# A change to a kernel

A Trainium2 kernel in raw Bass. Each change is traced through the code before it is run; then its result is given, and at the end why.

## The inputs

From the reference program:

~~~python
D_MODEL = 1024
BATCH = 1
SEQ = 512
DEPTH = 2
D_FF = 2816
N_MOD = 9
SSD_INNER = 1024
SSD_HEADDIM = 64
SSD_HEADS = SSD_INNER // SSD_HEADDIM
SSD_GROUPS = 2
SSD_STATE = 128
SSD_CONV = 5
SSD_CHUNK = 128
CONV_CH = SSD_INNER + 2 * SSD_GROUPS * SSD_STATE
MLA_HEADS = 8
QK_NOPE = 128
QK_ROPE = 64
V_DIM = 128
Q_LORA = 512
KV_LORA = 256
ATTN_WIDTH = MLA_HEADS * V_DIM
Q_BLOCK = 128
ROPE_THETA = 10000.0
IN_SPLITS = (SSD_INNER, CONV_CH, 2 * SSD_HEADS, Q_LORA, KV_LORA + QK_ROPE)
IN_COLS = sum(IN_SPLITS)
MIX_WIDTH = SSD_INNER + ATTN_WIDTH
EPS = 1e-6
kernel_name = 'hybrid_ssd_mla_macaron_encoder'
~~~

The reference program's inputs, by name, type and shape:

~~~text
x: float32 [1, 512, 1024]
c: float32 [1, 1024]
positions: int32 [1, 512]
ada_w: float32 [2, 1024, 9216]
ada_b: float32 [2, 9216]
norm_g: float32 [2, 3, 1024]
ffn_w_gate: float32 [2, 2, 1024, 2816]
ffn_w_up: float32 [2, 2, 1024, 2816]
ffn_w_down: float32 [2, 2, 2816, 1024]
w_in: float32 [2, 1024, 3424]
conv_w: float32 [2, 5, 1536]
conv_b: float32 [2, 1536]
dt_bias: float32 [2, 2, 16]
a_log: float32 [2, 2, 16]
d_skip: float32 [2, 16]
ssd_norm_g: float32 [2, 1024]
q_norm_g: float32 [2, 512]
w_q_b: float32 [2, 512, 1536]
kv_norm_g: float32 [2, 256]
w_kv_b: float32 [2, 256, 2048]
attn_norm_g: float32 [2, 1024]
w_out: float32 [2, 2048, 1024]
final_norm_g: float32 [1024]
~~~

## The kernel

This version passes the check below. Parts that the changes do not touch are left out, as marked.

~~~python
from contextlib import ExitStack
import numpy as np
import concourse.bass as bass
from concourse import mybir
F32 = mybir.dt.float32
F32R = mybir.dt.float32r
I32 = mybir.dt.int32
ACT = mybir.ActivationFunctionType
ALU = mybir.AluOpType
AXX = mybir.AxisListType.X
P = 128
DEPTH = 2
SEQ = 512
DM = 1024
DFF = 2816
KC = DM // P
FC = DFF // P
TC = SEQ // P
HEADS = 16
HD = 64
GRP = 2
# ... lines 22 to 24 left out
MH = 8
NOPE, ROPE, VD = 128, 64, 128
QL, KVL = 512, 256
QC, KVC = QL // P, KVL // P
# ... lines 29 to 32 left out
ITEM = 8 * P
UP_ITEMS = 2 * FC
DN_PER = 3
DN_ITEMS = KC * DN_PER
MX_ITEMS = 1 + CCH + 8 + QC + KVC + 1 + KC + 2 * 5 + KC
# ... lines 38 to 41 left out
I_DT, I_CONV, I_Z = 0, 1, 1 + CCH
I_QA = I_Z + 8
I_KV = I_QA + QC
I_KR = I_KV + KVC
I_OS = I_KR + 1
I_MLA = I_OS + KC
I_OA = I_MLA + 10
# ... lines 49 to 51 left out
P_SG = P_NG + 3 * KC
P_QG = P_SG + KC
P_KG = P_QG + QC
# ... lines 55 to 57 left out
P_AL = P_DB + 2 * HEADS
P_DS = P_AL + 2 * HEADS
# ... lines 60 to 66 stand in the diff
C3 = float(TWO_PI - C1 - C2)
# ... lines 68 to 70 left out
    def __init__(self, sem, per, first=0):
        self.sem, self.per, self.first = sem, per, first
    def at(self, layer, n):
        return layer * self.per + (self.first + n)
class Chain:
    def __init__(self, eng, sig, layer):
        self.eng, self.sig, self.layer, self.n = eng, sig, layer, 0
# ... lines 78 to 81 left out
def build_trunk(nc, xT, cT, pos, invf, consts, params, finalg, w_up, w_dn, w_mx, w_ada, out):
    ctx = ExitStack()
    base = -(-nc.sbuf_base // 32) * 32
    top = [base]
    def at(name, shape, dt, off):
        return nc.alloc_sbuf_tensor_at(name, shape, dt, offset=off)
# ... lines 88 to 96 left out
    hH = sb("h_hi", [P, KC, SEQ], F32R)
    hL = sb("h_lo", [P, KC, SEQ], F32R)
    raw = [sb(f"w_raw{j}", [P, ITEM]) for j in range(2)]
    wH = [sb(f"w_hi{j}", [P, ITEM], F32R) for j in range(2)]
    wL = [sb(f"w_lo{j}", [P, ITEM], F32R) for j in range(2)]
    cst = sb("consts_sb", [P, 5, P])
    triU, triL, ones, ident, perm = (cst[:, i, :] for i in range(5))
    cosT = sb("cosT", [P, SEQ])
    sinT = sb("sinT", [P, SEQ])
    par = sb("par", [P, NPAR])
    fing = sb("fing", [P, KC])
    mod = sb("mod", [P, 3, 3, KC])
# ... lines 109 to 114 stand in the diff
    ada_in = sb("ada_in", [P, 3, DM])
    acc = sb("ada_acc", [P, 3, DM])
    R0 = top[0]
    K = 1024
# ... lines 119 to 122 left out
    sqs = at("sq_sum", [P, SEQ], F32, R0 + 90 * K)
    prod = [ms, rstd]
    sq = at("scaled", [P, KC, SEQ], F32, R0)
    rawq = at("q_kv_raw", [P, 7, SEQ], F32, R0)
    zs = at("silu_z", [P, TC, DM], F32, R0 + 14 * K)
    xtok = at("x_tok", [P, TC, DM], F32, R0 + 30 * K)
    dec = at("decay", [P, 2, HEADS, P], F32, R0 + 46 * K)
    cbuf = at("conv_acc", [P, 2, SEQ], F32, R0 + 46 * K)
    xs = at("x_feat", [P, 2, SEQ], F32, R0 + 50 * K)
    xdt = at("x_dt", [P, 2, DM], F32, R0 + 62 * K)
    xw = at("x_w", [P, DM], F32, R0 + 70 * K)
# ... lines 134 to 140 stand in the diff
    cs3 = at("cs3", [P, 3, P], F32, R0 + 92 * K)
    assert R0 + 94 * K + 512 <= nc.sbuf_usable_end, (R0 + 94 * K + 512, nc.sbuf_usable_end)
    sbk = at("state_b", [P, 3, DM], F32, A0)
# ... lines 144 to 149 stand in the diff
    ofm = at("att_out", [P, MH, SEQ], F32, R0)
    qaH = at("qa_hi", [P, QC, SEQ], F32R, R0 + 16 * K)
    qaL = at("qa_lo", [P, QC, SEQ], F32R, R0 + 24 * K)
    ckH = at("ckv_hi", [P, KVC, SEQ], F32R, R0 + 32 * K)
    ckL = at("ckv_lo", [P, KVC, SEQ], F32R, R0 + 36 * K)
    krH = at("kr_hi", [P, SEQ], F32R, R0 + 40 * K)
    krL = at("kr_lo", [P, SEQ], F32R, R0 + 42 * K)
# ... lines 157 to 160 left out
    qnH = at("qn_hi", [P, 4, SEQ], F32R, R0 + 60 * K)
# ... lines 162 to 168 stand in the diff
    pr = at("probs", [P, 3, SEQ], F32, A0 + 16 * K)
    ms2, rstd2 = pr[:, 0, :], pr[:, 1, :]
    rt = [ms, rstd]
    sm = at("softmax_small", [P, 3, 4], F32, R0 + 92 * K)
    posi = at("pos_i", [P, SEQ], I32, R0)
# ... lines 174 to 179 stand in the diff
        return Signal(ctx.enter_context(nc.semaphore(name)), per, first)
    go = sem("go")
    passed = {e: sem(f"passed_{e}") for e in ("gp", "dve", "pe")}
    w_land = [sem(f"w_land{j}", 16 * NI // 2) for j in range(2)]
# ... lines 184 to 195 stand in the diff
    p_step = sem("prologue_step")
    trig_done = sem("trig_done")
    x_new = sem("x_new", 4 * KC, 2)
    sq_mul = sem("sq_mul", 3 * KC)
    sq_add = sem("sq_added", 3 * KC, KC + 1)
# ... lines 201 to 205 left out
    h_lo = sem("h_lo_done", 3 * KC)
# ... lines 207 to 209 left out
    ff_lo = sem("ff_lo_done", 2 * FC, 2)
# ... lines 211 to 214 left out
    trx = sem("x_transposed", len(TR))
# ... lines 216 to 221 stand in the diff
    cs_mm = sem("cs_mm", 1)
# ... lines 223 to 225 left out
    u_w = sem("xw_done", 6)
    st_mm = sem("state_mm", 6)
    st_up = sem("state_done", 6)
    cb_mm = sem("cb_mm", 1)
    cb_ok = sem("cb_masked_done", 1)
    r_land = [sem(f"rows_land{d}", 16 * TC) for d in range(2)]
    d_dif = sem("dif_done", 2 * TC)
    d_ex = sem("decay_exp", 2 * TC)
    m_ok = sem("m_done", 2 * TC)
    skip_x = sem("skip_x_done", TC)
    x_dt = sem("x_dt_done", 2 * TC)
    yd_mm = sem("ydiag_mm", TC)
    y_raw = sem("y_gated", TC)
    y_sq = sem("y_sq", 2 * TC)
    y_ms = sem("y_ms", TC)
    y_rs = sem("y_rs", TC)
# ... lines 242 to 245 left out
    y_lo = sem("y_lo_done", 2 * TC)
    l_sq = sem("lora_sq_done", 6)
    l_sum = sem("lora_sum", 2)
    l_ms = sem("lora_ms", 2)
    l_rs = sem("lora_rstd", 2)
    l_u = sem("lora_u", 6)
    l_hi = sem("lora_hi", 6)
    l_lo = sem("lora_lo", 6)
    rp_in = sem("rope_in", 5)
    rp_mm = sem("rope_rot", 5)
    rp_out = sem("rope_out", 5)
    rp_hi = sem("rope_hi", 5)
    rp_lo = sem("rope_lo", 5)
# ... lines 259 to 268 left out
    p_tr = sem("probs_T", MH * TC)
    p_hi = sem("pT_hi_done", MH * TC)
    p_lo = sem("pT_lo_done", MH * TC)
# ... lines 272 to 277 stand in the diff
    a_u = sem("att_u", MH)
    a_hi = sem("att_hi", MH)
    a_lo = sem("att_lo", MH)
# ... lines 281 to 288 left out
    def per_head(tile, d, c):
        col = (d * TC + c) * HEADS
        return tile[:, col:col + HEADS].unsqueeze(2).to_broadcast([P, HEADS, HD])
    def heads(t):
        return t.rearrange("p (h n) -> p h n", n=HD)
    @block.sync
# ... lines 295 to 301 stand in the diff
            src = w_ada[bass.ds(group * ADA_Q + (k * 3 + m), 1), :, :]
# ... lines 303 to 311 stand in the diff
                sp.dma_start(fing[:, :], finalg).then_inc(pos_land.sem, 16)
        with sp.Fori(0, DEPTH) as l:
            sp.wait_ge(x_new.sem, x_new.at(l, 0))
# ... lines 315 to 353 left out
        sp.wait_ge(stored.sem, 16)
    @block.gpsimd
    def _(gp):
# ... lines 357 to 362 stand in the diff
                gp.tensor_tensor(wL[slot][:, :], raw[slot][:, :], wH[slot][:, :],
                                 ALU.subtract).then_inc(w_lo.sem, 1)
# ... lines 365 to 368 left out
                gp.sem_inc(passed["gp"].sem, 1)
                gp.memset(acc[:, :, :], 0.0).then_inc(acc_zero.sem, 1)
            def ffn(j, first):
# ... lines 372 to 382 left out
                with gp.Fori(0, DN_ITEMS // 2 - 1) as i:
                    for q in range(2):
                        lo(i * 2 + (first + UP_ITEMS + 2 + q), q)
            ffn(0, 0)
# ... lines 387 to 414 stand in the diff
    @block.scalar
    def _(act):
# ... lines 417 to 422 left out
        with act.Fori(0, DEPTH) as l:
            def wait(sig, n):
                act.wait_ge(sig.sem, sig.at(l, n))
# ... lines 426 to 429 left out
            def root(dst, src, inverse, n, done):
                wait(inverse, n)
                act.activation(dst, src, ACT.Sqrt).then_inc(done.sem, 1)
# ... lines 433 to 458 left out
            def ahead(n):
                while issued[0] <= n:
                    m = FF_ITEMS + issued[0]
                    hi(m, m % 2, m // 2 + 1)
                    issued[0] += 1
            def used(n):
                ahead(n + 1)
# ... lines 466 to 471 stand in the diff
                    if s >= 2:
# ... lines 473 to 500 left out
            def load_rows(c):
                for d in range(2):
                    src = cs_dram[d:d + 1, :, c * P:(c + 1) * P].to_broadcast([P, HEADS, P])
                    act.dma_start(dec[:, d, :, :], src).then_inc(r_land[d].sem, 16)
            def decay_exp(c):
                for d in range(2):
                    wait(d_dif, 2 * c + d + 1)
                    act.activation(dec[:, d, :, :], dec[:, d, :, :], ACT.Exp).then_inc(d_ex.sem, 1)
            load_rows(0)
            for z in range(2):
                used(I_Z + 4 * z + 1)
                used(I_Z + 4 * z + 3)
# ... lines 513 to 556 stand in the diff
                for h in range(4):
                    act.activation(kH[:, h, :], ps[:, h, :], ACT.Copy).then_inc(k_hi.sem, 1)
                used(i0 + 1)
                for t in range(TC):
# ... lines 561 to 567 stand in the diff
                        act.activation(qnH[:, 2 * p + h, :], ps[:, 3 + 2 * p + h, :],
                                       ACT.Copy).then_inc(qn_hi.sem, 1)
                ahead(i0 + 6)
                for s in range(SOFT + 3):
# ... lines 572 to 583 left out
                    if 2 <= s < SOFT + 2:
                        m = n - 2
                        t = m % TC
                        wait(p_tr, m + 1)
# ... lines 588 to 597 stand in the diff
                act.activation(hH[:, c, :], ofm[:, c, :], ACT.Copy).then_inc(a_hi.sem, 1)
            ahead(MX_ITEMS - 1)
# ... lines 600 to 603 left out
    def _(dve):
# ... lines 605 to 608 left out
        def pro(ins):
# ... lines 610 to 632 stand in the diff
                pro(dve.tensor_scalar(ang[:, :], kk[:, :], invs[:, 0:1], None, ALU.mult))
                pro(dve.tensor_scalar(kk[:, :], ang[:, :], 1.0 / TWO_PI, ROUND, ALU.mult, ALU.add))
# ... lines 635 to 646 left out
        with dve.Fori(0, DEPTH) as l:
            do = Chain(dve, v_step, l)
            def wait(sig, n):
                dve.wait_ge(sig.sem, sig.at(l, n))
# ... lines 651 to 660 left out
            def mean(dst, bank, n, done):
                do(dve.tensor_scalar(dst, ps[:, bank, :], 1.0 / n, EPS, ALU.mult, ALU.add))
                dve.reciprocal(dst, dst).then_inc(done.sem, 1)
# ... lines 664 to 667 left out
                def lo(c):
                    wait(h_hi, n * KC + c + 1)
                    dve.scalar_tensor_tensor(hL[:, c, :], sq[:, c, :], mod[:, n, 0, c:c + 1],
                                             hH[:, c, :], ALU.add, ALU.subtract
                                             ).then_inc(h_lo.sem, 1)
# ... lines 673 to 682 left out
            def square(d, n, new):
                src = x[:, bass.ds(d, 1), :].rearrange("p a n -> p (a n)")
                wait(x_new, new)
                wait(sq_add, d + n * KC)
                dve.tensor_tensor(ms[:, :], src, src, ALU.mult).then_inc(sq_mul.sem, 1)
                wait(sq_mul, d + (n * KC + 1))
                dve.tensor_tensor(sqs[:, :], sqs[:, :], ms[:, :], ALU.add).then_inc(sq_add.sem, 1)
# ... lines 690 to 742 left out
            def halves(t):
# ... lines 744 to 752 stand in the diff
                dve.scalar_tensor_tensor(sab, sxr, -1.0, sxr, ALU.mult, ALU.max).then_inc(d_abs.sem, 1)
            def softplus_end():
# ... lines 755 to 765 left out
                for d in range(2):
                    ea = sea[:, d * HEADS:(d + 1) * HEADS].unsqueeze(1).to_broadcast([P, TC, HEADS])
                    last = dve.scalar_tensor_tensor(adv[:, d, :, :], dtv[:, d, :, :], -1.0, ea,
# ... lines 769 to 772 left out
            for s in range(CCH):
                wait(cen, s + 1)
                for k in (0, 1, 3, 4):
                    sh = k - KSZ // 2
                    a, b = max(0, -sh), min(SEQ, SEQ - sh)
                    ins = dve.scalar_tensor_tensor(
# ... lines 779 to 794 left out
            for d in range(2):
                for g in range(GRP):
                    tri = (triL if d else triU).unsqueeze(1).to_broadcast([P, TC, P])
                    ins = dve.tensor_tensor(cbm[:, d, :, g, :],
# ... lines 799 to 806 left out
            def weighted(d, c, n):
                if n:
                    wait(st_mm, n)
                dve.tensor_tensor(heads(xw[:, :]), heads(xtok[:, c, :]), per_head(uu, d, c),
                                  ALU.mult).then_inc(u_w.sem, 1)
            def bank2(b):
                return ps[:, b:b + 2, :].rearrange("p b n -> p (b n)")
            def add_state(dst, src, d, c, n):
                wait(st_mm, n + 1)
                if src is None:
                    dve.tensor_copy(dst, bank2(0)).then_inc(st_up.sem, 1)
                    return
                do(dve.tensor_tensor(heads(dst), heads(src), per_head(cdec, d, c), ALU.mult))
                dve.tensor_tensor(dst, dst, bank2(0), ALU.add).then_inc(st_up.sem, 1)
# ... lines 821 to 823 left out
            def differences(c):
                for d in range(2):
                    wait(r_land[d], 16 * (c + 1))
                    col = (d * TC + c) * HEADS
                    at_s = sxr[:, col:col + HEADS].unsqueeze(2).to_broadcast([P, HEADS, P])
# ... lines 829 to 849 stand in the diff
# ... lines 850 to 859 left out
# ... lines 860 to 871 stand in the diff
                        wait(y_lo, 2 * c + b)
                    gain = par[:, P_SG + 4 * b:P_SG + 4 * b + 4].unsqueeze(2).to_broadcast([P, 4, P])
# ... lines 874 to 877 left out
# ... lines 878 to 910 stand in the diff
                    wait(rp_lo, r)
                do(dve.tensor_tensor(rt[1][:, :], ps[:, 2, :], sinT[:, :], ALU.mult))
                do(dve.tensor_tensor(rt[0][:, :], rt[0][:, :], cosT[:, :], ALU.mult))
                dve.tensor_tensor(rt[0][:, :], rt[0][:, :], rt[1][:, :],
# ... lines 915 to 921 stand in the diff
                    dve.tensor_tensor(kL[:, h, :], ps[:, h, :], kH[:, h, :],
                                      ALU.subtract).then_inc(k_lo.sem, 1)
# ... lines 924 to 958 left out
            wait(a_sum, 1)
            mean(ms[:, :], 6, DM, a_ms)
# ... lines 961 to 967 stand in the diff
        dve.tensor_scalar(ms[:, :], ps[:, 6, :], 1.0 / DM, EPS,
                          ALU.mult, ALU.add).then_inc(p_step.sem, 1)
# ... lines 970 to 976 left out
    def _(pe):
        pe.sem_inc(w_used.sem, 2)
        pe.wait_ge(pos_land.sem, 64)
        def three(dst, aH, aL, bH, bL, first, last):
            pe.matmul(dst, aH, bH, start=first, stop=False)
            pe.matmul(dst, aH, bL, start=False, stop=False)
            return pe.matmul(dst, aL, bH, start=False, stop=last)
        with pe.Fori(0, DEPTH) as l:
            def wait(sig, n):
                pe.wait_ge(sig.sem, sig.at(l, n))
            def mod_vectors(g):
                wait(ada_done, ADA_Q * g)
                for q in range(3 * KC):
                    m, c = divmod(q, KC)
# ... lines 991 to 1002 stand in the diff
                          ).then_inc(n_sum.sem, 1)
            def blocks(dst, slot, n, rhsH, rhsL, k0=0, last=KC, width=P, off=0,
# ... lines 1005 to 1011 stand in the diff
                                k == 0, k == last - 1)
                return end
            def ffn(j, first):
# ... lines 1015 to 1018 left out
                with pe.Fori(0, FC // 2) as i:
                    for s in range(2):
                        for q in range(2):
                            free = sg_done if q == 0 else prod_done
# ... lines 1023 to 1032 stand in the diff
                        s, part = divmod(q, DN_PER)
                        if part == 0:
# ... lines 1035 to 1040 stand in the diff
            f = FF_ITEMS
            def ready(n):
                wait(w_lo, f + n + 1)
# ... lines 1044 to 1057 stand in the diff
                    if s >= 2:
# ... lines 1059 to 1064 stand in the diff
                    wait(csilu, c + 1)
# ... lines 1066 to 1092 left out
            def state(c, n):
                wait(u_w, n + 1)
                for g in range(GRP):
                    last = pe.matmul(ps[:, g, :], btok[:, c, g * NST:(g + 1) * NST],
                                     xw[:, g * SEQ:(g + 1) * SEQ], start=True, stop=True)
                last.then_inc(st_mm.sem, 1)
            wait(cs_cp, 1)
            for z in range(2):
                if z:
                    wait(z_ev, TC)
                for q in range(4):
# ... lines 1104 to 1113 left out
                    if n in (0, 2, 4):
# ... lines 1115 to 1151 stand in the diff
                        last = pe.matmul(ps[:, g, col:col + HD], dec[:, d, h, :],
# ... lines 1153 to 1158 stand in the diff
                for b in range(2):
                    for k in range(4):
                        col = (4 * b + k) * P
# ... lines 1162 to 1185 stand in the diff
                i0 = I_MLA + 5 * hg
# ... lines 1187 to 1190 left out
                for h in range(4):
                    for k in range(KVC):
                        w = slice((k * 4 + h) * P, (k * 4 + h + 1) * P)
                        last = three(ps[:, h, :], wH[slot][:, w], wL[slot][:, w],
# ... lines 1195 to 1200 stand in the diff
                        w = slice(k * SEQ, (k + 1) * SEQ)
# ... lines 1202 to 1221 left out
                for s in range(SOFT + 3):
# ... lines 1223 to 1244 left out
                    if 2 <= s < SOFT + 2:
# ... lines 1246 to 1249 left out
                        for k in range(TC):
# ... lines 1251 to 1259 stand in the diff
def chunks(v, n):
# ... lines 1261 to 1299 left out
    for hg in range(2):
# ... lines 1301 to 1320 left out
        first = m % ROPE < ROPE // 2
# ... lines 1322 to 1364 left out
~~~

## The check

Each version is built for the chip and then run in the instruction-level simulator with its race detector on. The run must end, and the outputs must be finite and agree with the reference within bounds. A version can fail by a data race, a semaphore race, a deadlock, NaN or inf, wrong values, a read of memory that it has not written, or a refusal by the build. The simulator fills memory that was never written with NaN and refuses most reads of bytes that still belong to an earlier tile.

## Change 1, to the kernel above

~~~diff
--- before.py
+++ after.py
@@ -60,7 +60,7 @@
 NPAR = P_DS + HEADS
 DVE_STEPS = 179
 ADA_Q = 24
-PRO_ANGLES = KC - 1 + 12
+PRO_ANGLES = 12
 TWO_PI = 2 * np.pi
 C1 = 6.28125
 C2 = float(np.array([np.array([TWO_PI - C1], np.float32).view(np.int32)[0] & -4096], np.int32).view(np.float32)[0])
@@ -109,6 +109,7 @@
     csil = sb("csil", [P, KC])
     cin = sb("cin", [P, KC])
     invs = sb("invs", [P, 1])
+    MS0 = top[0]
     ms = sb("ms", [P, SEQ])
     rstd = sb("rstd", [P, SEQ])
     A0 = top[0]
@@ -134,7 +135,8 @@
     yb = at("y_buf", [P, DM], F32, R0 + 74 * K)
     bfm = at("b_feat", [P, GRP, SEQ], F32, R0 + 74 * K)
     btok = at("b_tok", [P, TC, GRP * NST], F32, R0 + 78 * K)
-    sf = at("state_f", [P, DM], F32, R0 + 82 * K)
+    sf = [at("state_f1", [P, DM], F32, R0 + 82 * K), at("state_f2", [P, DM], F32, MS0),
+          at("state_f3", [P, DM], F32, R0 + 78 * K)]
     yt = at("y_feat", [P, 4, P], F32, R0 + 86 * K)
     small = at("ssd_small", [P, 8, P], F32, R0 + 88 * K)
     dtt, adt, sxr, sab, sp1, sp2, uu, sea = (small[:, i, :] for i in range(8))
@@ -144,6 +146,7 @@
     cbm = at("cb_masked", [P, 2, TC, GRP, P], F32, A0 + 12 * K)
     cfm = at("c_feat", [P, GRP, SEQ], F32, A0 + 20 * K)
     csT = at("cs_rows", [HEADS, 2, SEQ], F32, R0 + 62 * K)
+    dtf = at("dt_feat", [2 * HEADS, SEQ], F32, R0 + 62 * K)
     yt2 = at("y_part", [P, DM], F32, R0 + 94 * K + 512)
     assert R0 + 98 * K + 512 <= nc.sbuf_usable_end, (R0 / K, nc.sbuf_usable_end)
     ssq = at("y_ssq", [P, 8], F32, R0 + 92 * K + 1536)
@@ -162,7 +165,8 @@
     qnL = at("qn_lo", [P, 4, SEQ], F32R, R0 + 68 * K)
     qrH = at("qr_hi", [P, 2, SEQ], F32R, R0 + 76 * K)
     qrL = at("qr_lo", [P, 2, SEQ], F32R, R0 + 80 * K)
-    asq = at("att_sq", [P, MH, SEQ], F32, R0 + 44 * K)
+    asq = at("att_sq", [P, SEQ], F32, R0 + 44 * K)
+    asum = at("att_sq_sum", [P, SEQ], F32, R0 + 46 * K)
     ptH = at("pT_hi", [P, TC, SEQ], F32R, A0)
     ptL = at("pT_lo", [P, TC, SEQ], F32R, A0 + 8 * K)
     lsq = at("lora_sq", [P, 6, SEQ], F32, A0)
@@ -174,6 +178,7 @@
     ang = at("ang", [P, SEQ], F32, R0 + 2 * K)
     kk = at("turns", [P, SEQ], F32, R0 + 4 * K)
     tmp = at("ang_tmp", [P, SEQ], F32, R0 + 6 * K)
+    pro_in = at("ada_in_more", [P, 3, DM], F32, R0 + 16 * K)
     ps = ctx.enter_context(nc.psum_tensor("banks", [P, 8, SEQ], F32))
     cs_dram = nc.dram_tensor("cs_rows_dram", (2, HEADS, SEQ), F32, kind="Internal").ap()
     def sem(name, per=0, first=0):
@@ -184,12 +189,14 @@
     w_hi = sem("w_hi", NI)
     w_lo = sem("w_lo", NI, 2)
     w_used = sem("w_used", NI, 2)
-    ada_land = [sem(f"ada_land{m}", 16 * ADA_Q, 16 * 8) for m in range(3)]
+    ada_land = [sem(f"ada_land{m}", 16 * ADA_Q, 16 * 4) for m in range(3)]
+    pro_land = [sem(f"ada_more_land{m}") for m in range(3)]
     ada_done = sem("ada_done", 3 * ADA_Q, ADA_Q + 3)
     acc_zero = sem("acc_zero", 3, 1)
     mod_sum = sem("mod_sum", 3)
     c_land = sem("c_land")
     x_land = sem("x_land")
+    x_sq = sem("x_squared")
     pos_land = sem("pos_land")
     par_land = sem("par_land", 16)
     csil_done = sem("csil_done")
@@ -216,6 +223,8 @@
     tev = sem("x_tok_done", len(TR))
     z_ev = sem("z_done", 2 * TC)
     q_ev = sem("q_raw_done", 7)
+    dt_cp = sem("dt_copied", 1)
+    dt_tr = sem("dt_transposed", 1)
     d_abs = sem("dt_abs", 1)
     d_exp = sem("dt_exp", 2)
     a_dt = sem("a_dt_done", 1)
@@ -272,6 +281,7 @@
     o_mm = sem("o_mm", MH)
     o_ev = sem("o_done", MH)
     a_sq = sem("att_sq_done", MH)
+    a_add = sem("att_sq_added", MH - 1)
     a_sum = sem("att_sum", 1)
     a_ms = sem("att_ms", 1)
     a_rs = sem("att_rstd", 1)
@@ -295,7 +305,6 @@
     def _(sp):
         sp.dma_start(cin[:, :], cT).then_inc(c_land.sem, 16)
         sp.dma_start(cst[:, :, :], consts).then_inc(pos_land.sem, 16)
-        sp.dma_start(x[:, :, :], xT).then_inc(x_land.sem, 16)
         def ada_piece(group, k, m, wait):
             sp.wait_ge(ada_done.sem, wait)
             sp.wait_ge(go.sem, 1)
@@ -303,9 +312,12 @@
             sp.dma_start(ada_in[:, m, :], rows(src)).then_inc(ada_land[m].sem, 16)
         for k in range(KC):
             for m in range(3):
-                if k:
-                    sp.wait_ge(ada_done.sem, 3 + 3 * (k - 1) + m + 1)
-                sp.dma_start(ada_in[:, m, :], w_ada[k * 3 + m, :, :]).then_inc(ada_land[m].sem, 16)
+                if k > 1:
+                    sp.wait_ge(ada_done.sem, 3 + 3 * (k - 2) + m + 1)
+                dst, land = (pro_in, pro_land) if k % 2 else (ada_in, ada_land)
+                sp.dma_start(dst[:, m, :], w_ada[k * 3 + m, :, :]).then_inc(land[m].sem, 16)
+            if k == 0:
+                sp.dma_start(x[:, :, :], xT).then_inc(x_land.sem, 16)
             if k == 1:
                 sp.dma_start(posi[:, :], pos.to_broadcast([P, SEQ])).then_inc(pos_land.sem, 16)
                 sp.dma_start(invs[:, :], invf).then_inc(pos_land.sem, 16)
@@ -357,6 +369,13 @@
         gp.sem_inc(go.sem, 1)
         gp.sem_inc(w_lo.sem, 2)
         gp.memset(acc[:, :, :], 0.0).then_inc(acc_zero.sem, 1)
+        gp.wait_ge(x_land.sem, 16)
+        gp.tensor_tensor(sqs[:, :], x[:, 0, :], x[:, 0, :], ALU.mult).then_inc(sq_add.sem, 2)
+        for c in range(1, KC):
+            gp.wait_ge(sq_add.sem, c + 1)
+            gp.tensor_tensor(ms[:, :], x[:, c, :], x[:, c, :], ALU.mult).then_inc(x_sq.sem, 1)
+            gp.wait_ge(x_sq.sem, c)
+            gp.tensor_tensor(sqs[:, :], sqs[:, :], ms[:, :], ALU.add).then_inc(sq_add.sem, 1)
         with gp.Fori(0, DEPTH) as l:
             def lo(n, slot):
                 gp.wait_ge(w_hi.sem, w_hi.at(l, n + 1))
@@ -387,28 +406,48 @@
             f = FF_ITEMS
             lo(f, 0)
             lo(f + 1, 1)
-            with gp.Fori(1, I_OS // 2 + 1) as i:
+            with gp.Fori(1, (I_QA + 5) // 2) as i:
                 for q in range(2):
                     lo(i * 2 + (f + q), q)
             def wait(sig, n):
                 gp.wait_ge(sig.sem, sig.at(l, n))
-            for c in range(TC):
-                if c < TC - 1:
-                    wait(st_mm, 4 + c)
-                elif c:
-                    wait(yd_mm, c)
-                skip = par[:, P_DS:P_DS + HEADS].unsqueeze(2).to_broadcast([P, HEADS, HD])
-                gp.tensor_tensor(heads(xw[:, :]), heads(xtok[:, c, :]), skip,
+            def skip(c):
+                gain = par[:, P_DS:P_DS + HEADS].unsqueeze(2).to_broadcast([P, HEADS, HD])
+                gp.tensor_tensor(heads(xw[:, :]), heads(xtok[:, c, :]), gain,
                                  ALU.mult).then_inc(skip_x.sem, 1)
-                if c < TC - 1:
-                    wait(yd_mm, c + 1)
-                    for d in range(2):
-                        gp.tensor_tensor(heads(xdt[:, d, :]), heads(xtok[:, c + 1, :]),
-                                         per_head(dtt, d, c + 1), ALU.mult).then_inc(x_dt.sem, 1)
-                if c < TC - 2:
-                    gp.tensor_tensor(heads(xw[:, :]), heads(xtok[:, c + 1, :]),
-                                     per_head(uu, 0, c + 1), ALU.mult).then_inc(u_w.sem, 1)
-            with gp.Fori(I_OS // 2 + 1, MX_ITEMS // 2) as i:
+            wait(st_mm, 6)
+            skip(0)
+            lo(f + I_QA + 5, (I_QA + 5) % 2)
+            lo(f + I_QA + 6, (I_QA + 6) % 2)
+            for c in range(1, TC):
+                wait(yd_mm, c)
+                skip(c)
+                for d in range(2):
+                    gp.tensor_tensor(heads(xdt[:, d, :]), heads(xtok[:, c, :]),
+                                     per_head(dtt, d, c), ALU.mult).then_inc(x_dt.sem, 1)
+                if c == 1:
+                    lo(f + I_OS, I_OS % 2)
+                    lo(f + I_OS + 1, (I_OS + 1) % 2)
+            with gp.Fori(I_OS // 2 + 1, I_MLA // 2 + 3) as i:
+                for q in range(2):
+                    lo(i * 2 + (f + q), q)
+            def square_heads(hg):
+                for h in range(4 * hg, 4 * hg + 4):
+                    wait(o_ev, h + 1)
+                    first = asum if h == 0 else asq
+                    gp.tensor_tensor(first[:, :], ofm[:, h, :], ofm[:, h, :],
+                                     ALU.mult).then_inc(a_sq.sem, 1)
+                    wait(a_sq, h + 1)
+                    if h:
+                        gp.tensor_tensor(asum[:, :], asum[:, :], asq[:, :],
+                                         ALU.add).then_inc(a_add.sem, 1)
+                        wait(a_add, h)
+            lo(f + I_MLA + 6, 0)
+            square_heads(0)
+            for n in range(I_MLA + 7, I_OA + 2):
+                lo(f + n, n % 2)
+            square_heads(1)
+            with gp.Fori(I_OA // 2 + 1, MX_ITEMS // 2) as i:
                 for q in range(2):
                     lo(i * 2 + (f + q), q)
             ffn(1, FF_ITEMS + MX_ITEMS)
@@ -466,6 +505,8 @@
                 wait(w_used, FF_ITEMS + n + 1)
             ahead(1)
             norm(1)
+            used(I_DT)
+            act.activation(dtf[:, :], ps[0:2 * HEADS, 4, :], ACT.Copy).then_inc(dt_cp.sem, 1)
             for s in range(CCH + 2):
                 if s < CCH:
                     used(I_CONV + s)
@@ -513,44 +554,53 @@
                 for t in range(TC):
                     act.activation(zs[:, t, z * SEQ:(z + 1) * SEQ], ps[:, 4 + t, :],
                                    ACT.Silu).then_inc(z_ev.sem, 1)
+            decay_exp(0)
             for q in range(7):
+                if q == 5:
+                    ahead(I_QA + q + 1)
+                    wait(yd_mm, 1)
+                    load_rows(1)
                 used(I_QA + q)
-                act.activation(rawq[:, q, :], ps[:, q % 2, :], ACT.Copy).then_inc(q_ev.sem, 1)
+                act.activation(rawq[:, q, :], ps[:, 2 + q % 2, :], ACT.Copy).then_inc(q_ev.sem, 1)
             ahead(I_OS + 1)
-            decay_exp(0)
             for c in range(TC):
-                if c + 1 < TC:
+                if 1 <= c < TC - 1:
                     wait(yd_mm, c + 1)
                     load_rows(c + 1)
+                if c == TC - 2:
+                    for q in range(6):
+                        act.activation(lsq[:, q, :], rawq[:, q, :], ACT.Square
+                                       ).then_inc(l_sq.sem, 1)
                 wait(y_raw, c + 1)
                 for g in range(GRP):
                     act.activation(yt2[:, g * SEQ:(g + 1) * SEQ], yb[:, g * SEQ:(g + 1) * SEQ],
                                    ACT.Square, accum_out=ssq[:, g:g + 1]).then_inc(y_sq.sem, 1)
-                root(ssq[:, 4:6], ssq[:, 2:4], y_ms, c + 1, y_rs)
                 if c + 1 < TC:
                     decay_exp(c + 1)
+                root(ssq[:, 4:6], ssq[:, 2:4], y_ms, c + 1, y_rs)
+                if c == TC - 1:
+                    root(rstd[:, :], ms[:, :], l_ms, 1, l_rs)
+                    root(rstd2, ms2, l_ms, 2, l_rs)
                 for b in range(2):
                     wait(y_f, 2 * c + b + 1)
                     act.activation(hH[:, 4 * b:4 * b + 4, c * P:(c + 1) * P], yt[:, :, :],
                                    ACT.Copy).then_inc(y_hi.sem, 1)
-            ahead(I_MLA + 1)
-            wait(y_lo, 2 * TC)
+            def rope(r, src, dst, item):
+                if r:
+                    wait(rp_lo, r)
+                act.activation(rt[0][:, :], src, ACT.Copy).then_inc(rp_in.sem, 1)
+                ahead(item)
+                wait(rp_out, r + 1)
+                act.activation(dst, rt[0][:, :], ACT.Copy).then_inc(rp_hi.sem, 1)
             for c in range(6):
-                act.activation(lsq[:, c, :], rawq[:, c, :], ACT.Square).then_inc(l_sq.sem, 1)
-            root(rstd[:, :], ms[:, :], l_ms, 1, l_rs)
-            root(rstd2, ms2, l_ms, 2, l_rs)
-            for c in range(6):
+                if c % 2 == 0:
+                    ahead(I_OS + 2 + c // 2)
                 wait(l_u, c + 1)
                 dst = qaH[:, c, :] if c < QC else ckH[:, c - QC, :]
                 act.activation(dst, rawq[:, c, :], ACT.Copy).then_inc(l_hi.sem, 1)
-            def rope(r, src, dst):
-                if r:
-                    wait(rp_lo, r)
-                act.activation(rt[0][:, :], src, ACT.Copy).then_inc(rp_in.sem, 1)
-                wait(rp_out, r + 1)
-                act.activation(dst, rt[0][:, :], ACT.Copy).then_inc(rp_hi.sem, 1)
+            ahead(I_OS + 5)
             wait(l_lo, 6)
-            rope(0, rawq[:, 6, :], krH[:, :])
+            rope(0, rawq[:, 6, :], krH[:, :], I_OS + 6)
             for hg in range(2):
                 i0 = I_MLA + 5 * hg
                 used(i0)
@@ -561,7 +611,7 @@
                     act.activation(vH[:, t, :], ps[:, 4 + t, :], ACT.Copy).then_inc(v_hi.sem, 1)
                 used(i0 + 2)
                 for p in range(2):
-                    rope(1 + 2 * hg + p, ps[:, p, :], qrH[:, p, :])
+                    rope(1 + 2 * hg + p, ps[:, p, :], qrH[:, p, :], i0 + 3)
                 for p in range(2):
                     used(i0 + 3 + p)
                     for h in range(2):
@@ -588,10 +638,6 @@
                         act.activation(ptH[:, :, t * P:(t + 1) * P],
                                        ps[:, 6 + m % 2, :].rearrange("p (k n) -> p k n", k=TC),
                                        ACT.Copy).then_inc(p_hi.sem, 1)
-            ahead(I_OA + 1)
-            wait(o_ev, MH)
-            for c in range(MH):
-                act.activation(asq[:, c, :], ofm[:, c, :], ACT.Square).then_inc(a_sq.sem, 1)
             root(rstd[:, :], ms[:, :], a_ms, 1, a_rs)
             for c in range(MH):
                 wait(a_u, c + 1)
@@ -610,23 +656,18 @@
             ins.then_inc(p_step.sem, 1)
             steps[0] += 1
             dve.wait_ge(p_step.sem, steps[0])
-        dve.wait_ge(x_land.sem, 16)
-        dve.tensor_tensor(sqs[:, :], x[:, 0, :], x[:, 0, :], ALU.mult).then_inc(sq_add.sem, 2)
-        for c in range(1, KC):
-            dve.wait_ge(sq_add.sem, c + 1)
-            pro(dve.tensor_tensor(ms[:, :], x[:, c, :], x[:, c, :], ALU.mult))
-            dve.tensor_tensor(sqs[:, :], sqs[:, :], ms[:, :], ALU.add).then_inc(sq_add.sem, 1)
         dve.wait_ge(csil_done.sem, 1)
         dve.wait_ge(acc_zero.sem, 1)
-        def ada_piece(m, scalar, landed, own):
+        def ada_piece(m, scalar, landed, own, piece=ada_in):
             for sig, n in (landed, own):
                 dve.wait_ge(sig.sem, n)
-            dve.scalar_tensor_tensor(acc[:, m, :], ada_in[:, m, :], scalar, acc[:, m, :],
+            dve.scalar_tensor_tensor(acc[:, m, :], piece[:, m, :], scalar, acc[:, m, :],
                                      ALU.mult, ALU.add).then_inc(ada_done.sem, 1)
         for k in range(KC):
             for m in range(3):
-                ada_piece(m, csil[:, k:k + 1], (ada_land[m], 16 * (k + 1)),
-                          (ada_done, 3 * k + m + 1))
+                ada_piece(m, csil[:, k:k + 1],
+                          ((pro_land if k % 2 else ada_land)[m], 16 * (k // 2 + 1)),
+                          (ada_done, 3 * k + m + 1), pro_in if k % 2 else ada_in)
             if k == 1:
                 dve.wait_ge(pos_land.sem, 64)
                 pro(dve.tensor_copy(kk[:, :], posi[:, :]))
@@ -744,9 +785,9 @@
                 return t.rearrange("p (d t h) -> p d t h", d=2, t=TC)
             dtv, adv, xrv = halves(dtt), halves(adt), halves(sxr)
             def softplus_start():
-                wait(w_used, f + I_DT + 1)
+                wait(dt_tr, 1)
                 for d in range(2):
-                    src = ps[:, 4, 0:P].rearrange("p (t d h) -> p d t h", d=2, t=TC)[:, d, :, :]
+                    src = ps[:, 5, 0:P].rearrange("p (t d h) -> p d t h", d=2, t=TC)[:, d, :, :]
                     bias = par[:, P_DB + d * HEADS:P_DB + (d + 1) * HEADS]
                     do(dve.tensor_tensor(xrv[:, d, :, :], src,
                                          bias.unsqueeze(1).to_broadcast([P, TC, HEADS]), ALU.add))
@@ -829,21 +870,23 @@
                     do(dve.tensor_tensor(dec[:, d, :, :], dec[:, d, :, :], at_s, ALU.subtract))
                     dve.tensor_scalar(dec[:, d, :, :], dec[:, d, :, :], 0.0, None,
                                       ALU.min).then_inc(d_dif.sem, 1)
-            def masked(c):
-                for d in range(2):
-                    wait(d_ex, 2 * c + d + 1)
-                    view = dec[:, d, :, :].rearrange("p (g h) n -> p g h n", g=GRP)
-                    cb = cbm[:, d, c, :, :].unsqueeze(2).to_broadcast([P, GRP, HEADS // GRP, P])
-                    dve.tensor_tensor(view, view, cb, ALU.mult).then_inc(m_ok.sem, 1)
+            def masked(c, d):
+                wait(d_ex, 2 * c + d + 1)
+                view = dec[:, d, :, :].rearrange("p (g h) n -> p g h n", g=GRP)
+                cb = cbm[:, d, c, :, :].unsqueeze(2).to_broadcast([P, GRP, HEADS // GRP, P])
+                dve.tensor_tensor(view, view, cb, ALU.mult).then_inc(m_ok.sem, 1)
             differences(0)
             for d in range(2):
                 dve.tensor_tensor(heads(xdt[:, d, :]), heads(xtok[:, 0, :]), per_head(dtt, d, 0),
                                   ALU.mult).then_inc(x_dt.sem, 1)
             weighted(0, 0, 3)
-            masked(0)
+            for d in range(2):
+                masked(0, d)
+            for c in range(TC - 1):
+                if c:
+                    weighted(0, c, 3 + c)
+                add_state(sf[c][:, :], sf[c - 1][:, :] if c else None, 0, c, 3 + c)
             for c in range(TC):
-                if c < TC - 1:
-                    add_state(sf[:, :], sf[:, :] if c else None, 0, c, 3 + c)
                 wait(yd_mm, c + 1)
                 part = bank2(0)
                 for d in range(2):
@@ -860,12 +903,19 @@
                 do(dve.tensor_scalar(ssq[:, 2:4], ssq[:, 0:2], 1.0 / SEQ, EPS, ALU.mult, ALU.add))
                 dve.reciprocal(ssq[:, 2:4], ssq[:, 2:4]).then_inc(y_ms.sem, 1)
                 if c + 1 < TC:
-                    masked(c + 1)
+                    masked(c + 1, 0)
+                else:
+                    wait(l_sum, 1)
+                    mean(ms[:, :], 4, QL, l_ms)
+                    wait(l_sum, 2)
+                    mean(ms2, 5, KVL, l_ms)
                 wait(y_rs, c + 1)
                 for g in range(GRP):
                     half = yb[:, g * SEQ:(g + 1) * SEQ]
                     dve.tensor_scalar(half, half, ssq[:, 4 + g:5 + g], None,
                                       ALU.mult).then_inc(y_nm.sem, 1)
+                if c + 1 < TC:
+                    masked(c + 1, 1)
                 for b in range(2):
                     wait(y_tr, 2 * c + b + 1)
                     if 2 * c + b:
@@ -878,33 +928,21 @@
                     put = (slice(None), slice(4 * b, 4 * b + 4), slice(c * P, (c + 1) * P))
                     dve.tensor_tensor(hL[put], yt[:, :, :], hH[put],
                                       ALU.subtract).then_inc(y_lo.sem, 1)
-            def mix_residual(first, squares=False):
-                if squares:
-                    do(dve.memset(sqs[:, :], 0.0))
-                for d in range(KC):
-                    wait(w_used, f + first + d + 1)
-                    dve.scalar_tensor_tensor(x[:, d, :], ps[:, 4 + d % 2, :], mod[:, 1, 2, d:d + 1],
-                                             x[:, d, :], ALU.mult, ALU.add).then_inc(x_new.sem, 1)
-                    if squares:
-                        square(d, 1, 2 * KC + d + 1)
-            mix_residual(I_OS)
+            def mix_residual(first, d, bank):
+                wait(w_used, f + first + d + 1)
+                dve.scalar_tensor_tensor(x[:, d, :], ps[:, bank + d % 2, :], mod[:, 1, 2, d:d + 1],
+                                         x[:, d, :], ALU.mult, ALU.add).then_inc(x_new.sem, 1)
             def scaled(src, gain, row, n, sig_u, sig_hi, sig_lo, dsts, count):
+                def lo(c):
+                    wait(sig_hi, c + 1)
+                    h, lo_ = dsts(c)
+                    dve.tensor_tensor(lo_, src[:, c, :], h, ALU.subtract).then_inc(sig_lo.sem, 1)
                 for c in range(n, n + count):
                     dve.scalar_tensor_tensor(src[:, c, :], src[:, c, :], gain(c), row,
                                              ALU.mult, ALU.mult).then_inc(sig_u.sem, 1)
-                    wait(sig_hi, c + 1)
-                    h, lo_ = dsts(c)
-                    dve.tensor_tensor(lo_, src[:, c, :], h, ALU.subtract).then_inc(sig_lo.sem, 1)
-            wait(l_sum, 1)
-            mean(ms[:, :], 6, QL, l_ms)
-            wait(l_sum, 2)
-            mean(ms2, 7, KVL, l_ms)
-            wait(l_rs, 1)
-            scaled(rawq, lambda c: par[:, P_QG + c:P_QG + c + 1], rstd[:, :], 0, l_u, l_hi, l_lo,
-                   lambda c: (qaH[:, c, :], qaL[:, c, :]), QC)
-            wait(l_rs, 2)
-            scaled(rawq, lambda c: par[:, P_KG + c - QC:P_KG + c - QC + 1], rstd2, QC,
-                   l_u, l_hi, l_lo, lambda c: (ckH[:, c - QC, :], ckL[:, c - QC, :]), KVC)
+                    if c > n:
+                        lo(c - 1)
+                lo(n + count - 1)
             def rope(r, dstH, dstL):
                 wait(rp_mm, r + 1)
                 if r:
@@ -915,7 +953,18 @@
                                   ALU.add).then_inc(rp_out.sem, 1)
                 wait(rp_hi, r + 1)
                 dve.tensor_tensor(dstL, rt[0][:, :], dstH, ALU.subtract).then_inc(rp_lo.sem, 1)
-            rope(0, krH[:, :], krL[:, :])
+            for d in range(KC):
+                mix_residual(I_OS, d, 6)
+                if d < 2:
+                    wait(l_rs, 1)
+                    scaled(rawq, lambda c: par[:, P_QG + c:P_QG + c + 1], rstd[:, :], 2 * d,
+                           l_u, l_hi, l_lo, lambda c: (qaH[:, c, :], qaL[:, c, :]), 2)
+                if d == 2:
+                    wait(l_rs, 2)
+                    scaled(rawq, lambda c: par[:, P_KG + c - QC:P_KG + c - QC + 1], rstd2, QC,
+                           l_u, l_hi, l_lo, lambda c: (ckH[:, c - QC, :], ckL[:, c - QC, :]), KVC)
+                if d == 4:
+                    rope(0, krH[:, :], krL[:, :])
             for hg in range(2):
                 for h in range(4):
                     wait(k_hi, 4 * hg + h + 1)
@@ -961,7 +1010,10 @@
             wait(a_rs, 1)
             scaled(ofm, lambda c: par[:, P_AG + c:P_AG + c + 1], rstd[:, :], 0, a_u, a_hi, a_lo,
                    lambda c: (hH[:, c, :], hL[:, c, :]), MH)
-            mix_residual(I_OA, True)
+            do(dve.memset(sqs[:, :], 0.0))
+            for d in range(KC):
+                mix_residual(I_OA, d, 4)
+                square(d, 1, 2 * KC + d + 1)
             ffn(1, FF_ITEMS + MX_ITEMS)
             assert do.n == DVE_STEPS, do.n
         dve.wait_ge(f_sum.sem, 1)
@@ -991,12 +1043,6 @@
                     last = pe.matmul(ps[:, 7, q:q + 1], acc[:, m, c * P:(c + 1) * P],
                                      ones[:, 0:1], start=True, stop=True)
                 last.then_inc(mod_sum.sem, 1)
-            def sum_features(bank, src, n, sig, base, done):
-                for c in range(n):
-                    wait(sig, base + c + 1)
-                    last = pe.matmul(ps[:, bank, :], ones, src[:, c, :],
-                                     start=(c == 0), stop=(c == n - 1))
-                last.then_inc(done.sem, 1)
             def sum_squares(n):
                 wait(sq_add, n * KC)
                 pe.matmul(ps[:, 6, :], ones, sqs[:, :], start=True, stop=True
@@ -1005,7 +1051,7 @@
                        arrive=None):
                 for b in range(n):
                     if arrive is not None:
-                        wait(h_lo, arrive + b + 1)
+                        wait(arrive[0], arrive[1] + b + 1)
                     w = slice(b * width + off, b * width + off + P)
                     k = k0 + b
                     end = three(dst, wH[slot][:, w], wL[slot][:, w], rhsH[:, k, :], rhsL[:, k, :],
@@ -1023,10 +1069,9 @@
                             wait(free, i * 2 + (FC * j + s - 1))
                             wait(w_lo, i * 4 + (first + 2 * s + q + 1))
                             blocks(ps[:, 2 * q + s, :], q, KC, hH, hL,
-                                   arrive=None if s or q else 2 * j * KC).then_inc(w_used.sem, 1)
+                                   arrive=None if s or q else (h_lo, 2 * j * KC)).then_inc(w_used.sem, 1)
                 if j == 0:
                     mod_vectors(1)
-                wait(ff_lo, FC * (j + 1))
                 pe.sem_inc(passed["pe"].sem, 1)
                 with pe.Fori(0, KC // 2) as i:
                     for q in range(6):
@@ -1035,6 +1080,7 @@
                             wait(x_new, i * 2 + (3 * KC * j + s - 1))
                         wait(w_lo, i * 6 + (first + UP_ITEMS + q + 1))
                         n = min(8, FC - 8 * part)
+                        wait(ff_lo, FC * j + 8 * part + n)
                         blocks(ps[:, 4 + s, :], q % 2, n, ffH, ffL, 8 * part,
                                FC).then_inc(w_used.sem, 1)
             ffn(0, 0)
@@ -1044,14 +1090,12 @@
                 return n % 2
             mod_vectors(2)
             sum_squares(1)
-            wait(h_lo, 2 * KC)
             slot = ready(I_DT)
-            for t in range(TC):
-                for k in range(KC):
-                    w = slice(k * 32, k * 32 + 32)
-                    tok = slice(t * P, (t + 1) * P)
-                    last = three(ps[:, 4, t * 32:(t + 1) * 32], hH[:, k, tok], hL[:, k, tok],
-                                 wH[slot][:, w], wL[slot][:, w], k == 0, k == KC - 1)
+            for k in range(KC):
+                wait(h_lo, KC + k + 1)
+                w = slice(k * 2 * HEADS, (k + 1) * 2 * HEADS)
+                last = three(ps[0:2 * HEADS, 4, :], wH[slot][:, w], wL[slot][:, w],
+                             hH[:, k, :], hL[:, k, :], k == 0, k == KC - 1)
             last.then_inc(w_used.sem, 1)
             for s in range(CCH + 2):
                 if s < CCH:
@@ -1059,6 +1103,13 @@
                         wait(conv, s - 1)
                     slot = ready(I_CONV + s)
                     blocks(ps[:, s % 2, :], slot, KC, hH, hL).then_inc(w_used.sem, 1)
+                if s == 0:
+                    wait(dt_cp, 1)
+                    for t in range(TC):
+                        last = pe.transpose(ps[:, 5, t * 2 * HEADS:(t + 1) * 2 * HEADS],
+                                            dtf[:, t * P:(t + 1) * P],
+                                            ident[0:2 * HEADS, 0:2 * HEADS])
+                    last.then_inc(dt_tr.sem, 1)
                 if s - 2 in TR:
                     c = s - 2
                     n = TR.index(c)
@@ -1115,37 +1166,24 @@
                         if n:
                             wait(st_up, n // 2)
                         state(3 - n // 2, n // 2)
-            wait(st_up, 3)
-            for q in range(7):
-                if q >= 2:
-                    wait(q_ev, q - 1)
-                slot = ready(I_QA + q)
-                blocks(ps[:, q % 2, :], slot, KC, hH, hL).then_inc(w_used.sem, 1)
-            wait(z_ev, 2 * TC)
-            wait(q_ev, 7)
-            wait(cb_ok, 1)
-            for c in range(TC):
+            def off_diagonal(c):
                 tok = slice(c * P, (c + 1) * P)
                 if c:
                     wait(y_raw, c)
                 for d in range(2):
                     if c == (TC - 1 if d else 0):
                         continue
-                    src = sbk[:, c, :] if d else sf[:, :]
-                    if not d:
-                        wait(st_up, 3 + c)
+                    src = sbk[:, c, :] if d else sf[c - 1][:, :]
                     for g in range(GRP):
-                        last = pe.matmul(ps[:, 2 + 2 * d + g, :], cfm[:, g, tok],
-                                         src[:, g * SEQ:(g + 1) * SEQ], start=True, stop=True)
-                if c < TC - 1:
-                    state(c, 3 + c)
-                    wait(st_up, 4 + c)
+                        pe.matmul(ps[:, 2 + 2 * d + g, :], cfm[:, g, tok],
+                                  src[:, g * SEQ:(g + 1) * SEQ], start=True, stop=True)
                 wait(skip_x, c + 1)
                 for g in range(GRP):
                     pe.matmul(ps[:, g, :], ident, xw[:, g * SEQ:(g + 1) * SEQ],
                               start=True, stop=False)
+            def diagonal(c):
+                wait(x_dt, 2 * c + 2)
                 wait(m_ok, 2 * c + 2)
-                wait(x_dt, 2 * c + 2)
                 for h in range(HEADS):
                     g, col = divmod(h * HD, SEQ)
                     for d in range(2):
@@ -1153,6 +1191,7 @@
                                          xdt[:, d, h * HD:(h + 1) * HD],
                                          start=False, stop=(h % 8 == 7 and d == 1))
                 last.then_inc(yd_mm.sem, 1)
+            def transposed(c):
                 wait(y_nm, 2 * c + 2)
                 if c:
                     wait(y_lo, 2 * c)
@@ -1162,24 +1201,49 @@
                         last = pe.transpose(ps[:, 6 + b, k * P:(k + 1) * P], yb[:, col:col + P],
                                             ident)
                     last.then_inc(y_tr.sem, 1)
-            def out_half(first, new):
-                for d in range(KC):
-                    wait(x_new, new + d - 1)
-                    slot = ready(first + d)
-                    blocks(ps[:, 4 + d % 2, :], slot, KC, hH, hL).then_inc(w_used.sem, 1)
-            wait(y_lo, 2 * TC)
-            out_half(I_OS, KC)
-            for c in range(6):
-                wait(l_sq, c + 1)
-                bank, k, n = (6, c, QC) if c < QC else (7, c - QC, KVC)
-                last = pe.matmul(ps[:, bank, :], ones, lsq[:, c, :], start=(k == 0), stop=(k == n - 1))
-                if k == n - 1:
-                    last.then_inc(l_sum.sem, 1)
+            wait(cb_ok, 1)
+            for q in range(7):
+                if q >= 2:
+                    wait(q_ev, q - 1)
+                slot = ready(I_QA + q)
+                blocks(ps[:, 2 + q % 2, :], slot, KC, hH, hL).then_inc(w_used.sem, 1)
+                if q < 3:
+                    wait(st_up, 3 + q)
+                    state(q, 3 + q)
+                if q == 4:
+                    wait(st_up, 6)
+                    wait(z_ev, 2 * TC)
+                    off_diagonal(0)
+                    diagonal(0)
+            wait(q_ev, 7)
+            for c in range(TC):
+                if c + 1 < TC:
+                    off_diagonal(c + 1)
+                    transposed(c)
+                    diagonal(c + 1)
+                else:
+                    for q in range(6):
+                        wait(l_sq, q + 1)
+                        bank, k, n = (4, q, QC) if q < QC else (5, q - QC, KVC)
+                        last = pe.matmul(ps[:, bank, :], ones, lsq[:, q, :],
+                                         start=(k == 0), stop=(k == n - 1))
+                        if k == n - 1:
+                            last.then_inc(l_sum.sem, 1)
+                    transposed(c)
             def rotate(r):
                 wait(rp_in, r + 1)
                 pe.matmul(ps[:, 2, :], perm, rt[0][:, :], start=True, stop=True
                           ).then_inc(rp_mm.sem, 1)
-            rotate(0)
+            def out_half(first, new, bank, arrive=None):
+                for d in range(KC):
+                    wait(x_new, new + d - 1)
+                    slot = ready(first + d)
+                    blocks(ps[:, bank + d % 2, :], slot, KC, hH, hL,
+                           arrive=None if d else arrive).then_inc(w_used.sem, 1)
+                    if first == I_OS and d == 4:
+                        rotate(0)
+            wait(y_lo, 2 * TC)
+            out_half(I_OS, KC, 6)
             wait(l_lo, 6)
             wait(rp_lo, 1)
             for hg in range(2):
@@ -1195,6 +1259,8 @@
                                      ckH[:, k, :], ckL[:, k, :], k == 0, k == KVC - 1)
                 last.then_inc(w_used.sem, 1)
                 slot = ready(i0 + 1)
+                if hg == 0:
+                    wait(x_new, 2 * KC)
                 for t in range(TC):
                     tok = slice(t * P, (t + 1) * P)
                     for k in range(KVC):
@@ -1251,9 +1317,9 @@
                             last = pe.transpose(ps[:, 6 + m % 2, k * P:(k + 1) * P],
                                                 pr[:, m % 3, k * P:(k + 1) * P], ident)
                         last.then_inc(p_tr.sem, 1)
-            sum_features(6, asq, MH, a_sq, 0, a_sum)
-            wait(a_lo, MH)
-            out_half(I_OA, 2 * KC)
+            wait(a_add, MH - 1)
+            pe.matmul(ps[:, 6, :], ones, asum[:, :], start=True, stop=True).then_inc(a_sum.sem, 1)
+            out_half(I_OA, 2 * KC, 4, (a_lo, 0))
             ffn(1, FF_ITEMS + MX_ITEMS)
         pe.wait_ge(sq_add.sem, sq_add.at(DEPTH, 0))
         pe.matmul(ps[:, 6, :], ones, sqs[:, :], start=True, stop=True).then_inc(f_sum.sem, 1)
~~~

### Trace

1. The diff, in order.
- `PRO_ANGLES` becomes 12. `MS0` names the offset of `ms`.
- `sf` becomes three tiles at R0+82K, MS0 and R0+78K. `dtf` goes to R0+62K. `asq` shrinks and `asum` is added at R0+46K. `pro_in` goes to R0+16K.
- The prologue ada pieces alternate buffers and semaphores. The x squares move to gp (`x_sq`, `sq_add`).
- The gp order of `lo`, `skip` and `xdt` changes, and `square_heads` is added.
- The dt projection is computed feature-major in bank 4, copied, and transposed into bank 5.
- ACT: `decay_exp(0)` is earlier, q uses banks 2/3, and `lsq`, the roots and `rope` move.
- DVE: `masked` is split, states are hoisted, and `mean` uses banks 4/5. `mix_residual` is interleaved, and `scaled` is pipelined.
- PE: finer `ff_lo` and `h_lo` waits, and the chunk stages are reordered.

2. Prologue steps. Seven `pro` calls leave DVE and the constant falls by KC-1 = 7, so they agree. On gp, `sq_add` goes to 2 for c=0. At c=1 the wait is 2, `ms` is written, `x_sq`=1 is awaited, and the add gives 3. The last gives 9 = KC+1, the declared first. Each `ms` rewrite follows the add that read it.

3. Ada pieces. Even k fills `ada_in` four times per m, so 64 = the new first of `ada_land`. `(k//2+1)*16` gives 16, 16, 32, 32 up to 64, 64. SP at k=2, m=0 waits `ada_done` ≥ 4, which is piece (0,0) on top of 3. `pro_in` is R0+16..28K, clear of `posi`, `ang`, `kk`, `tmp` at 0..8K.

4. dt. The weights slice is [128,32] as lhsT and h is [128,512], so the output is 32 partitions by 512, one bank. `dtf` is [32,512]. Each transpose gives [128,32] at column t*32, the layout the view `(t d h)` expects. The identity is 32x32. DVE waits `dt_tr`. `csT` and `xdt` share R0+62K but follow the softplus that consumed bank 5. ACT runs `used(I_DT)` before its copy, and PE waits `dt_cp` only after conv item 0, whose `hi` came from `ahead(1)`. No cycle appears.

5. gp item count. With I_QA=21, I_OS=28, I_MLA=36, I_OA=46 and 54 items, the first loop covers 2..25. Then come 26, 27, then 28, 29, then 30..41, then 42, 43..47 and 48..53. None is missed, and the slots follow parity.

6. Could PE and gp lock at q=4? PE waits `st_up` 6, `skip_x` 1, `x_dt` 2 and `m_ok` 2. gp reaches `skip(0)` after item 25 and `st_mm` 6, which PE issued at q=2. DVE reaches the states after `masked(0)`, fed by the early `decay_exp(0)`. ACT at q=5 issues items up to 27, and `hi(27)` needs item 25 used, which holds before PE's waits. No lock.

7. States. `sf[2]` covers R0+78..82K, exactly `btok`. Its first write follows `wait(st_mm, 6)`, the last reader of `btok`. `sf[1]` covers `ms` and `rstd`. The next `mean(ms)` is at c=3 after `yd_mm` 4, past `off_diagonal(2)`. The read of `sf[0]` by the next state waits `st_mm` 5, which PE issues only after `st_up` 4, so DVE's read-after-write is closed. The Trainium skill (VectorE page) warns that program order alone would not close it.

8. Chunk loop. For c=0, PE runs off(1), transposed(0), diagonal(1). DVE gives `masked(1,0)`, `y_nm`, `masked(1,1)`, then waits `y_tr`, which precedes diagonal(1). ACT runs `decay_exp(1)` before `y_ms`. `differences` must sit in the left-out lines before the `ssq` work, since no printed line before `masked` issues it and `masked` waits on its exp. `load_rows(1)` is issued at q=5, and 2 and 3 at c=1, 2. This closes.

9. Banks. q uses 2 and 3 and `q_ev` 7 precedes `off_diagonal(1)`, the first write of 2/3 there. State uses 0 and 1. Banks 4/5 for the lora sums follow `y_raw` 3, since off(3) skips d=1. Banks 6/7 for `out_half` follow `y_lo` 8. V into banks 4..7 waits `x_new` 2*KC. A PSUM collision between two engines needs both in one bank and quadrant at once (the Trainium skill's PSUM page), and these waits prevent it.

10. `lsq` at A0..12K lies on `sbk`. ACT writes it at c=2 after `yd_mm` 3, and the last `sbk` read is in off(2). `ms2`/`rstd2` at A0+16..20K lie on `cbm` (A0+12..20K). The last `cbm` read is `masked(3,1)` at c=2, before `mean(ms2)` at c=3.

11. Interleaved out half. DVE d=0 needs `l_hi` 2. ACT's `ahead(30)` needs item 28, which PE has done. `ahead(31)` needs 29, `ahead(32)` needs 30, and `ahead(33)` needs 31, with `x_new` from mix 1. `rotate(0)` after item 32 waits `rp_in`, given after `l_lo` 6 from DVE d=2. `ahead(34)` needs 32, used before the rotate. It ends without a cycle. The `do` total stays: two means, one memset, the same state and rope steps, so 179.

12. Do `asq` and `asum` (R0+44..48K) overlap live tiles? gp now writes them from `o_ev` 1 on, while attention continues. Printed neighbours are `krL` to 44K and `qnH` from 60K. The offsets of `kH`, `kL`, `vH`, `vL` are left out. They total 32K, more than the 16K gap, so some lie elsewhere. The deciding lines are not printed, so this stays a risk of a data race.

13. `square_heads` counts: `asum` takes head 0, then each add is followed by `wait(a_add, h)`, 7 in all, and PE waits 7. gp holds items 43 on until `o_ev` 4, and 41 and 42 are already split, so hg=1 can begin. ff_lo waits reach 8, 16, 22 per part, and part 2 has n=6.

14. Every printed count, alias and bank closes. The riskiest visible access is `sf[2]` over `btok`, closed by `wait(st_mm, n + 1)` with n=5. The unprinted K/V placement against `asq` leaves the main doubt. The forecast is a pass.

Verdict before the run: it passes the check (chance of passing: 68 in 100).

### Result

The version passed the check.

## Why change 1 passed

A near version failed with a data race:

~~~text
PsumBankConflict: PSUM bank conflict (core 0): PE WRITE(banks) and the earlier DVE READ(banks) both use PSUM bank 6, partitions 0-31, and nothing orders them: the earlier instruction is DVE instruction #390 and engine PE is only synchronized with DVE instructions through #389.
[cut]
~~~

From that version to this one:

~~~diff
--- before.py
+++ after.py
@@ -1260,4 +1260,6 @@
                 last.then_inc(w_used.sem, 1)
                 slot = ready(i0 + 1)
+                if hg == 0:
+                    wait(x_new, 2 * KC)
                 for t in range(TC):
                     tok = slice(t * P, (t + 1) * P)
~~~

The tight spot is the handoff of banks 6 and 7. `mix_residual(I_OS, d, 6)` now reads them on DVE, and the V projection then has PE write banks 4 to 7. The waits inside `out_half` stop short: at d = 7, `wait(x_new, new + d - 1)` asks for count KC + 6, which covers residual updates d = 0 to 5. `wait(rp_lo, 1)` no longer helps either. `rope(0, krH[:, :], krL[:, :])` used to follow all the mixes on DVE, and now runs at d == 4. Updates 6 (bank 6) and 7 (bank 7) are therefore left open.

The line `wait(x_new, 2 * KC)` under `if hg == 0:` demands all eight updates before V is written. The near version lacks exactly that wait. Its message reports a PE write against an earlier DVE read in bank 6, with PE synchronized only through the instruction before. The pair is likely V at t = 2 against the read of update d = 6.

The rule is the message's, and the Trainium skill's PSUM page agrees: two engines need ordering per bank and quadrant.

On a chip. No chip run of this version is shown, and a pass in the simulator leaves that open.

The trace in hindsight. The forecast was right. Step 9 decided it for these banks: it names the `x_new` wait of 2*KC before V fills banks 4..7. It does not say that the earlier waits cover only updates 0 to 5, nor that moving `rope(0)` to d == 4 removed the old cover. Step 14 picked `sf[2]` over `btok` as the riskiest access instead; that alias is closed as stated.

Step 8 inferred the place of `differences` from left-out lines. Step 12 rested on left-out K/V offsets, and its doubt about `asq` and `asum` is settled for the simulator by the pass.

To carry over. When a change moves a DVE reader to other PSUM banks and also moves a step whose semaphore used to imply that all reads were done, recount which reads each remaining PE wait covers before the next write to those banks.
